# A change to a kernel

A Trainium2 kernel in raw Bass. Each change is traced through the code before it is run; then its result is given, and at the end why.

## The inputs

From the reference program:

~~~python
D_MODEL = 1024
BATCH = 1
SEQ = 512
DEPTH = 1
HEAD_DIM = 64
DSA_HEADS = 8
DSA_Q_RANK = 256
DSA_KV_RANK = 128
IDX_HEADS = 4
IDX_DIM = 64
DSA_TOPK_MAX = 256
MOBA_HEADS = 8
MOBA_BLOCK = 256
MOBA_TOPK = 3
D_FF = 2816
N_MOD = 9
DSA_Q_CHUNK = 128
MOBA_Q_CHUNK = 16
EPS = 1e-6
DSA_WIDTH = DSA_HEADS * HEAD_DIM
MOBA_WIDTH = MOBA_HEADS * HEAD_DIM
IN_SPLITS = (DSA_Q_RANK, DSA_KV_RANK, IDX_DIM, IDX_HEADS, MOBA_WIDTH, MOBA_WIDTH, MOBA_WIDTH, D_MODEL, D_MODEL)
IN_WIDTH = DSA_Q_RANK + DSA_KV_RANK + IDX_DIM + IDX_HEADS + 3 * MOBA_WIDTH + 2 * D_MODEL
kernel_name = "hybrid_dsa_moba_macaron_adaln"
_drawn_inputs = setup_inputs
def setup_inputs(seed: int = 0) -> dict:
    key = jax.random.key(seed)
    ks = jax.random.split(key, 32)
    def nrm(k, shape, scale):
        return jax.random.normal(k, shape, jnp.float32) * scale
    def gain(k, shape):
        return 1.0 + 0.02 * jax.random.normal(k, shape, jnp.float32)
    L = DEPTH
    return {
        "x": nrm(ks[0], (BATCH, SEQ, D_MODEL), 1.0),
        "c": nrm(ks[1], (BATCH, D_MODEL), 1.0),
        "w_ada": nrm(ks[2], (L, D_MODEL, N_MOD * D_MODEL), 0.1 * D_MODEL ** -0.5),
        "b_ada": nrm(ks[3], (L, N_MOD * D_MODEL), 0.01),
        "g_ffn1": gain(ks[4], (L, D_MODEL)),
        "w1_ffn1": nrm(ks[5], (L, D_MODEL, D_FF), D_MODEL ** -0.5),
        "w3_ffn1": nrm(ks[6], (L, D_MODEL, D_FF), D_MODEL ** -0.5),
        "w2_ffn1": nrm(ks[7], (L, D_FF, D_MODEL), D_FF ** -0.5),
        "g_mix": gain(ks[8], (L, D_MODEL)),
        "w_in": nrm(ks[9], (L, D_MODEL, IN_WIDTH), D_MODEL ** -0.5),
        "g_cq": gain(ks[10], (L, DSA_Q_RANK)),
        "g_ckv": gain(ks[11], (L, DSA_KV_RANK)),
        "g_kidx": gain(ks[12], (L, IDX_DIM)),
        "b_kidx": nrm(ks[13], (L, IDX_DIM), 0.01),
        "w_uq": nrm(ks[14], (L, DSA_Q_RANK, DSA_HEADS, HEAD_DIM), DSA_Q_RANK ** -0.5),
        "w_qidx": nrm(ks[15], (L, DSA_Q_RANK, IDX_HEADS, IDX_DIM), DSA_Q_RANK ** -0.5),
        "w_uk": nrm(ks[16], (L, DSA_KV_RANK, DSA_HEADS, HEAD_DIM), DSA_KV_RANK ** -0.5),
        "w_uv": nrm(ks[17], (L, DSA_KV_RANK, DSA_HEADS, HEAD_DIM), DSA_KV_RANK ** -0.5),
        "w_proj_dsa": nrm(ks[18], (L, DSA_WIDTH, D_MODEL), DSA_WIDTH ** -0.5),
        "w_proj_moba": nrm(ks[19], (L, MOBA_WIDTH, D_MODEL), MOBA_WIDTH ** -0.5),
        "w_out": nrm(ks[20], (L, D_MODEL, D_MODEL), D_MODEL ** -0.5),
        "g_ffn2": gain(ks[21], (L, D_MODEL)),
        "w1_ffn2": nrm(ks[22], (L, D_MODEL, D_FF), D_MODEL ** -0.5),
        "w3_ffn2": nrm(ks[23], (L, D_MODEL, D_FF), D_MODEL ** -0.5),
        "w2_ffn2": nrm(ks[24], (L, D_FF, D_MODEL), D_FF ** -0.5),
        "g_final": gain(ks[25], (D_MODEL,)),
    }
def setup_inputs(seed=0):
    import zlib
    import numpy as np
    out = dict(_drawn_inputs(seed))
    spreads = {}
    factors = {'g_ffn1': 2.668, 'g_ckv': 8.0, 'b_kidx': 2.989, 'g_ffn2': 7.078, 'g_final': 2.799}
    for name, (base, spread) in spreads.items():
        noise = np.random.default_rng([zlib.crc32(name.encode()), seed]).standard_normal(out[name].shape)
        drawn = base * np.exp(spread * noise) if base else spread * noise
        out[name] = __import__('jax').numpy.asarray(drawn.astype(out[name].dtype))
    for name, factor in factors.items():
        out[name] = (out[name] * factor).astype(out[name].dtype)
    return out
~~~

## The kernel

This version passes the check below. Parts that the changes do not touch are left out, as marked.

~~~python
from contextlib import ExitStack
import concourse.bass as bass
from concourse import mybir
F32 = mybir.dt.float32
F32R = mybir.dt.float32r
ALU = mybir.AluOpType
ACT = mybir.ActivationFunctionType
AX = mybir.AxisListType
P = 128
SEQ = 512
D_MODEL = 1024
D_FF = 2816
HEADS = 8
HEAD_DIM = 64
IDX_HEADS = 4
TOPK = 128
EPS = 1e-6
KD = D_MODEL // P
KF = D_FF // P
KH = KF // 2
QT = SEQ // P
HP = HEADS // 2
N_MOD = 9
RAW = 4
SPL = 2
U_UP = [0, 108]
U_DOWN = [44, 152]
U_LAT = 60
U_QKV = 64
U_GATE = 76
U_MERGE = 92
U_OUT = 100
# ... lines 33 to 40 stand in the diff
def build_layer(nc, x_in, c_in, w_ada, b_ada, g_ffn1, w1_ffn1, w3_ffn1, w2_ffn1, g_mix, w_in, g_cq, g_ckv,
                g_kidx, b_kidx, w_uq, w_qidx, w_uk, w_uv, w_proj_dsa, w_proj_moba, w_out, g_ffn2, w1_ffn2,
                w3_ffn2, w2_ffn2, g_final, out):
    ctx = ExitStack()
    with ctx:
        base = -(-nc.sbuf_base // 64) * 64
        def at(name, shape, offset, dt=F32):
            return nc.alloc_sbuf_tensor_at(name, [P] + shape, dt, offset=base + offset)
# ... lines 49 to 51 left out
        xT = at("xT", [KD, SEQ], 45056)
        h_hi = at("h_hi", [KD, SEQ], 61440, F32R)
        h_lo = at("h_lo", [KD, SEQ], 77824, F32R)
        big = 94208
        g_hi = at("g_hi", [KF, SEQ], big, F32R)
        g_lo = at("g_lo", [KF, SEQ], big + 45056, F32R)
# ... lines 58 to 64 stand in the diff
        dv = at("dv", [QT, SEQ], big + 16384)
        qi = at("qi", [2, SEQ], big + 24576)
        ki = at("ki", [SEQ], big + 28672)
# ... lines 68 to 86 left out
        s_uv = at("s_uv", [SEQ], big + 92160)
        lat_r = at("lat_r", [2, SEQ], big + 108544)
        kn = at("kn", [QT, P], big + 112640)
# ... lines 90 to 97 stand in the diff
        cols = at("cols", [P], msc + 1024)
        rows = at("rows", [P], big + 81920)
        ada_acc = at("ada_acc", [2, P], msc + 1536)
        mods = at("mods", [N_MOD * KD], msc + 2560)
        c_act = at("c_act", [KD], msc + 2880)
        a_mul = at("a_mul", [3, KD], msc + 2944)
        o_mul = at("o_mul", [3, KD], msc + 3072)
        stats = at("stats", [QT, 6], msc + 3200)
        mean = at("mean", [QT, 2], msc + 3328)
        k_rstd = at("k_rstd", [QT, 2], msc + 3392)
        widx = at("widx", [QT, IDX_HEADS], msc + 3456)
# ... lines 109 to 114 stand in the diff
            return ctx.enter_context(nc.semaphore(name))
        s_in = sem("s_in")
        s_rows = sem("s_rows")
        raw_in = [sem(f"raw_in{r}") for r in range(RAW)]
        hi_done = sem("hi_done")
        lo_done = sem("lo_done")
        unit_done = sem("unit_done")
        silu_done = sem("silu_done")
        g_done = sem("g_done")
# ... lines 124 to 150 stand in the diff
        xt_psum = sem("xt_psum")
        mod_done = sem("mod_done")
# ... lines 153 to 183 left out
        mg_y = sem("mg_y")
        yhi_done = sem("yhi_done")
# ... lines 186 to 191 stand in the diff
        def ktiles(w):
            return w.rearrange("(k p) n -> p k n", p=P)
# ... lines 194 to 197 left out
        w_ada_v = ktiles(w_ada[0])
# ... lines 199 to 203 left out
        def split(u):
            return u + 1 + RAW
# ... lines 206 to 220 left out
        def split_lo(dve, u4, j, nk):
            dve.wait_ge(hi_done, 4 * u4 + j + 1)
            nc.vector.tensor_tensor(w_lo[j % SPL][:, 0:nk * P], raw[j][:, 0:nk * P],
                                    w_hi[j % SPL][:, 0:nk * P].bitcast(F32), ALU.subtract).then_inc(lo_done, 1)
# ... lines 225 to 227 left out
        def lo_u(dve, u):
            if u < N_UNITS:
                split_lo(dve, u // 4, u % 4, nk_of(u))
        def mm3(bank, j, kk, rhs_hi, rhs_lo, start, stop):
            hi = w_hi[j % SPL][:, kk * P:(kk + 1) * P]
            lo = w_lo[j % SPL][:, kk * P:(kk + 1) * P]
            nc.tensor.matmul(ps[:, bank, :], hi, rhs_hi, start=start, stop=False)
            nc.tensor.matmul(ps[:, bank, :], hi, rhs_lo, start=False, stop=False)
            return nc.tensor.matmul(ps[:, bank, :], lo, rhs_hi, start=False, stop=stop)
        def unit(bank, j, rhs_hi, rhs_lo, nk=KD, k0=0, start=True, stop=True):
            for kk in range(nk):
# ... lines 239 to 293 stand in the diff
                    load_cols(sp, U_UP[f] + 4 * i + j, j, w_up[f][j % 2], i * (2 * P) + (j // 2) * P, 0, KD)
            with sp.Fori(0, KD // 2) as i:
                for j in range(4):
                    load_cols(sp, U_DOWN[f] + 4 * i + j, j, w_dn[f], i * (2 * P) + (j // 2) * P, (j % 2) * KH, KH)
        def pe_ada(pe, n, slot):
# ... lines 299 to 329 stand in the diff
            split_hi(act, U_UP[f] // 4 + i + (jp == 1), (2 * jp + 2) % 4, nk)
            act.wait_ge(unit_done, u + 1 + SPL)
            act.wait_ge(g_done, pair + 1)
            nc.scalar.activation(tmp[:, jp, :], ps[:, 2 * jp, :], ACT.Silu).then_inc(silu_done, 1)
            split_hi(act, U_UP[f] // 4 + i + (jp == 1), (2 * jp + 3) % 4, nk)
            act.wait_ge(g_done, pair + 1 + 2)
            nc.scalar.activation(g_hi[:, bass.ds(2 * i + jp, 1), :], tmp[:, 2 + jp:3 + jp, :],
                                 ACT.Copy).then_inc(ghi_done, 1)
            if f == 0:
# ... lines 339 to 345 stand in the diff
            for q in (2, 3):
                split_lo(dve, U_UP[f] // 4 + i + (jp == 1), (2 * jp + q) % 4, nk)
            dve.wait_ge(silu_done, pair + 1)
            dve.wait_ge(unit_done, U_UP[f] + 4 * i + 2 * jp + 2 + SPL)
            nc.vector.tensor_tensor(tmp[:, 2 + jp, :], tmp[:, jp, :], ps[:, 2 * jp + 1, :],
                                    ALU.mult).then_inc(g_done, 1)
            dve.wait_ge(ghi_done, pair + 1)
            nc.vector.tensor_tensor(g_lo[:, bass.ds(2 * i + jp, 1), :], tmp[:, 2 + jp:3 + jp, :],
                                    g_hi[:, bass.ds(2 * i + jp, 1), :].bitcast(F32), ALU.subtract).then_inc(glo_done, 1)
        def pairs(eng, f, step):
            with eng.Fori(0, KF // 2 - 1) as i:
                step(eng, f, i, 0, KD)
                step(eng, f, i, 1, KD)
            step(eng, f, KF // 2 - 1, 0, KD)
            step(eng, f, KF // 2 - 1, 1, KH)
# ... lines 361 to 369 stand in the diff
        def dve_down(dve, f):
            if f == 0:
# ... lines 372 to 396 stand in the diff
        block = ctx.enter_context(nc.Block())
        @block.sync
        def _(sp):
            for r, src in ((R_BADA, b_ada), (R_G1, g_ffn1), (R_GM, g_mix), (R_G2, g_ffn2), (R_CQ, g_cq), (R_CKV, g_ckv),
                           (R_C, c_in)):
                v = src[0].rearrange("(r n) -> r n", n=P)
                sp.dma_start(rows[r:r + v.shape[0], :], v).then_inc(s_rows, 16)
            sp.dma_start(rows[R_GF:R_GF + KD, :], g_final.rearrange("(r n) -> r n", n=P)).then_inc(s_rows, 16)
            for r, src in ((R_GK, g_kidx), (R_BK, b_kidx)):
                for half in range(2):
# ... lines 407 to 415 stand in the diff
            for q in range(4):
                load_cols(sp, U_QKV + q, q, w_in_v, QKV_COL + q * P, 0, KD)
            sp.wait_ge(unit_done, done(U_LAT - 1))
            sp.dma_start(s_uq[:], w_uq[0].rearrange("(k p) h d -> p k (h d)", p=P)).then_inc(small_in, 16)
            sp.dma_start(s_qidx[:], w_qidx[0].rearrange("(k p) h d -> p k (h d)", p=P)).then_inc(small_in, 16)
            sp.dma_start(s_uk[:], w_uk[0].rearrange("p h d -> p (h d)")).then_inc(small_in, 16)
            sp.dma_start(s_uv[:], w_uv[0].rearrange("p h d -> p (h d)")).then_inc(small_in, 16)
            with sp.Fori(0, 6) as i:
                for j in range(4):
                    load_cols(sp, U_QKV + 4 + 4 * i + j, j, w_in_v, i * (4 * P) + (QKV_COL + (4 + j) * P), 0, KD)
            for q in range(KD):
                load_unit(sp, U_MERGE + q, q % 4, w_pd_v[:, :, q * P:(q + 1) * P], w_pm_v[:, :, q * P:(q + 1) * P], KD)
# ... lines 428 to 439 stand in the diff
            pe.sem_inc(ada_used, 2)
            pe.wait_ge(s_rows, 16 * 12)
            pe.wait_ge(const_done, 2)
            nc.tensor.transpose(ps[:, B_MOD, 0:N_ROWS], rows[0:N_ROWS, :], ident[0:N_ROWS, 0:N_ROWS]).then_inc(cols_psum, 1)
            pe.wait_ge(s_in, 16 * QT)
            for k in range(KD):
                bank = (0, 1, 2, 3)[k % 4]
                if k >= 4:
                    pe.wait_ge(x_done, k - 3)
# ... lines 449 to 478 stand in the diff
            nc.tensor.matmul(ps[:, 4, :], ones[:, :], lat_sq[:, 0, :], start=True, stop=False)
            nc.tensor.matmul(ps[:, 4, :], ones[:, :], lat_sq[:, 1, :], start=False, stop=True).then_inc(lat_psum, 1)
            nc.tensor.matmul(ps[:, 6, :], ones[:, :], lat_sq[:, 2, :], start=True, stop=True).then_inc(lat_psum, 1)
            pe.wait_ge(evac, 4)
            for t in range(QT):
                last = nc.tensor.transpose(ps[:, 7, t * 68:(t + 1) * 68], kiw[0:68, t * P:(t + 1) * P], ident[0:68, 0:68])
            last.then_inc(lat_psum, 1)
# ... lines 486 to 488 left out
            for t in range(QT):
                last = nc.tensor.transpose(ps[:, 7, t * P:(t + 1) * P], kn[:, t, :], ident[:, :])
            last.then_inc(kn_psum, 1)
            pe.wait_ge(small_in, 64)
            for n in range(14):
# ... lines 494 to 496 left out
                if n < 6:
                    for r in range(2):
                        w = s_qidx[:, r, n * P:(n + 1) * P] if n < 2 else s_uq[:, r, (n - 2) * P:(n - 1) * P]
                        last = nc.tensor.matmul(ps[:, bank, :], w, cq[:, r, :], start=r == 0, stop=r == 1)
                elif n < 10:
                    last = nc.tensor.matmul(ps[:, bank, :], s_uk[:, (n - 6) * P:(n - 5) * P], ckv[:, :], start=True, stop=True)
                else:
                    last = nc.tensor.matmul(ps[:, bank, :], ckv[:, (n - 10) * P:(n - 9) * P], s_uv[:, :], start=True, stop=True)
# ... lines 505 to 508 left out
            for t in range(QT):
# ... lines 510 to 514 left out
                for hp in range(HP):
                    last = nc.tensor.transpose(ps[:, bank, hp * P:(hp + 1) * P], mvT[:, hp, t * P:(t + 1) * P], ident[:, :])
# ... lines 517 to 541 left out
            def transposes(n):
# ... lines 543 to 546 left out
                for s in range(c + 1):
                    last = nc.tensor.transpose(ps[:, B_T[n % 2], s * P:(s + 1) * P], prob[:, n % 3, s * P:(s + 1) * P], ident[:, :])
                last.then_inc(pt_psum, 1)
            def values(n):
# ... lines 551 to 556 left out
                for s in range(c + 1):
                    last = nc.tensor.matmul(ps[64 * e:64 * e + 64, B_O[pair % 2], c * P:(c + 1) * P],
# ... lines 559 to 568 left out
            for q in range(KD):
# ... lines 570 to 572 left out
                for half in range(2):
                    for kk in range(HP):
                        tile = (1 - half) * HP + kk
                        pe.wait_ge(olo_done, 2 * HP if half == 0 else HP)
                        last = mm3(2 * (q % 2) + half, q, half * HP + kk, h_hi[:, tile, :], h_lo[:, tile, :], kk == 0, kk == HP - 1)
                last.then_inc(unit_done, 1)
            for q in range(KD):
                u = U_OUT + q
                pe.wait_ge(lo_done, split(u))
                if q < 4:
                    pe.wait_ge(mg_free, 2 * KD if q >= 2 else 2 * KD - 2)
                else:
                    pe.wait_ge(x_done, 2 * KD + q - 3)
                for kk in range(KD):
                    if q == 0:
                        pe.wait_ge(ylo_done, kk + 1)
                    last = mm3(q % 4, u, kk, y_hi[:, kk, :], y_lo[:, kk, :], kk == 0, kk == KD - 1)
# ... lines 590 to 612 stand in the diff
            def copy_out(u, dst, func=ACT.Copy, scale=1.0):
                act.wait_ge(unit_done, done(u))
                nc.scalar.activation(dst, ps[:, u % 4, :], func, scale=scale).then_inc(evac, 1)
            lat = [cq[:, 0, :], cq[:, 1, :], ckv[:, :], kiw[:, :]]
            for q in range(16):
                u = U_LAT + q
# ... lines 619 to 632 left out
            for c in range(1, QT):
                for h in range(IDX_HEADS):
# ... lines 635 to 639 left out
                    nc.scalar.activation(relu[:, n % 3, 0:(c + 1) * P], ps[:, 4 + n % 3, 0:(c + 1) * P], ACT.Relu,
                                         scale=(IDX_HEADS * 64) ** -0.5).then_inc(is_relu, 1)
# ... lines 642 to 651 left out
            def exps(n):
                c = steps[n][3]
                act.wait_ge(m_done, n + 1)
                nc.scalar.activation(prob[:, n % 3, 0:(c + 1) * P], prob[:, n % 3, 0:(c + 1) * P], ACT.Exp,
                                     bias=nmax[:, n % 4, :], accum_out=psumq[:, n % 4, :]).then_inc(e_done, 1)
# ... lines 657 to 663 left out
            def o_high(pair):
                act.wait_ge(pv_done, 8 * (pair + 1))
                nc.scalar.activation(h_hi[:, pair, :], ps[:, B_O[pair % 2], :], ACT.Copy).then_inc(ohi_done, 1)
# ... lines 667 to 673 left out
            for q in range(KD):
                hi_u(act, U_MERGE + q + 2)
# ... lines 676 to 722 stand in the diff
            dve_h(dve, 1)
            for q in range(4):
                lo_u(dve, U_LAT + q + 2)
            lo_u(dve, U_QKV + 2)
            lo_u(dve, U_QKV + 3)
            dve.wait_ge(lat_psum, 1)
            nc.vector.tensor_scalar(lat_r[:, 0, :], ps[:, 4, :], 1.0 / 256, EPS, ALU.mult, ALU.add).then_inc(lat_dve, 1)
            dve.wait_ge(lat_psum, 2)
            nc.vector.tensor_scalar(lat_r[:, 1, :], ps[:, 6, :], 1.0 / 128, EPS, ALU.mult, ALU.add).then_inc(lat_dve, 1)
            dve.wait_ge(lat_psum, 3)
            nc.vector.tensor_copy(kw[:, :, :], ps[:, 7, 0:QT * 68].rearrange("p (t n) -> p t n", t=QT)).then_inc(lat_dve, 1)
# ... lines 734 to 745 left out
            for t in range(QT):
                for half in range(2):
                    last = nc.vector.tensor_scalar(kn[:, t, 64 * half:64 * half + 64], kw[:, t, 0:64], mean[:, t, 0:1],
# ... lines 749 to 844 left out
            for q in range(KD):
                lo_u(dve, U_MERGE + q + 2)
                dve.wait_ge(unit_done, done(U_MERGE + q))
                m = mrg[:, q % 2]
                nc.vector.tensor_tensor(m[:, 0, :], ps[:, 2 * (q % 2), :], gate[:, q, :], ALU.mult).then_inc(mg_free, 1)
                nc.vector.tensor_tensor(m[:, 1, :], ps[:, 2 * (q % 2) + 1, :], gate[:, KD + q, :], ALU.mult).then_inc(mg_free, 1)
                dve.wait_ge(mg_free, 2 * q + 2)
                nc.vector.tensor_tensor(m[:, 2, :], m[:, 0, :], m[:, 1, :], ALU.add).then_inc(mg_y, 1)
# ... lines 853 to 882 stand in the diff
                for r, m in enumerate((4, 2)):
                    pool.wait_ge(step, at_ + r + 1)
                    nc.gpsimd.tensor_tensor(a[:, 0:m, :], a[:, 0:m, :], a[:, m:2 * m, :], ALU.add).then_inc(step, 1)
                pool.wait_ge(step, at_ + 3)
                if wait_last is not None:
# ... lines 888 to 907 stand in the diff
            nc.gpsimd.affine_select(out=dist[:, :], in_=dist[:, :], compare_op=ALU.is_ge, fill=MASKED, base=SEQ - P,
                                    pattern=[[-1, SEQ]], channel_multiplier=1).then_inc(dist_done, 1)
            for r, src in enumerate((cq[:, 0, :], cq[:, 1, :], ckv[:, :])):
                pool.wait_ge(evac, r + 1)
                nc.gpsimd.tensor_tensor(lat_sq[:, r, :], src, src, ALU.mult).then_inc(lsq_done, 1)
            pool.wait_ge(is_acc, 3 * IDX_HEADS)
            for c in range(1, QT):
# ... lines 915 to 923 stand in the diff
def kernel(**inputs):
    import numpy as _np
# ... lines 926 to 938 left out
~~~

## The check

Each version is built for the chip and then run in the instruction-level simulator with its race detector on. The run must end, and the outputs must be finite and agree with the reference within bounds. A version can fail by a data race, a semaphore race, a deadlock, NaN or inf, wrong values, a read of memory that it has not written, or a refusal by the build. The simulator fills memory that was never written with NaN and refuses most reads of bytes that still belong to an earlier tile. The race detector takes semaphore waits and drains, with what follows from them, as order. Queue order serves between TensorE's matmuls and transposes, except in the row-tile case below; on another engine it does not order a compute instruction's write after an earlier compute instruction's read, whatever the distance. It also counts as data races, when nothing orders them, two engines on one PSUM bank and 32-partition quadrant, reads included; two matmuls from different row tiles of one tiling mode into one bank and quadrant; and two Pool instructions in which different Q7 cores both read or both write the same 16 partitions, the cores being counted from each operand's start partition. A wait on an engine's compute instruction covers its earlier compute instructions. Most reads of SBUF or PSUM bytes last written under another tensor's name are refused, padding included.

## Change 1, to the kernel above

~~~diff
--- before.py
+++ after.py
@@ -33,8 +33,9 @@
 QKV_COL = 452
 R_BADA, R_G1, R_GM, R_G2, R_GF, R_CQ, R_CKV, R_C, R_GK, R_BK = 0, 72, 80, 88, 96, 104, 106, 107, 115, 116
 N_ROWS = 117
-ADA_FIRST = 20
-ADA_DVE = 8
+ADA_FIRST = 2 * KD
+ADA_GROUPS = 4
+N_ADA = N_MOD * KD - ADA_FIRST
 MASKED = -1.0e30
 FUTURE = -3.0e38
 TAKEN = -3.3e38
@@ -58,7 +59,7 @@
         tmp = at("tmp", [4, SEQ], big + 90112)
         nrm = at("nrm", [4, SEQ], big + 81920)
         ada = at("ada", [4, KD, P], big + 98304)
-        ada0 = at("ada0", [ADA_FIRST, KD, P], big)
+        ada0 = at("ada0", [ADA_GROUPS, KD, 4 * P], big)
         x_tok = at("x_tok", [QT, D_MODEL], big + 98304)
         dq = at("dq", [HP, SEQ], big)
         dk = at("dk", [HP, SEQ], big + 8192)
@@ -90,8 +91,8 @@
         y_hi = at("y_hi", [KD, SEQ], big + 38912, F32R)
         y_lo = at("y_lo", [KD, SEQ], big + 55296, F32R)
         mrg = at("mrg", [2, 3, SEQ], big)
-        out_tok = at("out_tok", [QT, D_MODEL], big)
-        fin = at("fin", [2, SEQ], big + 16384)
+        out_tok = at("out_tok", [QT, D_MODEL], big + 98304)
+        fin = at("fin", [2, SEQ], 61440)
         msc = big + 114688
         ident = at("ident", [P], msc)
         ones = at("ones", [P], msc + 512)
@@ -109,6 +110,9 @@
         nmax = at("nmax", [4, 1], msc + 3520)
         psumq = at("psumq", [4, 1], msc + 3552)
         rsum = at("rsum", [4, 1], msc + 3584)
+        eps = at("eps", [1], msc + 3616)
+        warm = at("warm", [1], msc + 3648)
+        rtok = at("rtok", [QT], msc + 3680)
         ps = ctx.enter_context(nc.psum_tensor("ps", [P, 8, SEQ], F32))
         B_SUM, B_MOD = 4, 5
         def sem(name):
@@ -124,27 +128,24 @@
         ghi_done = sem("ghi_done")
         glo_done = sem("glo_done")
         x_done = sem("x_done")
-        sq_sem = sem("sq_sem")
+        sq_done = sem("sq_done")
+        acc_done = sem("acc_done")
         sum_done = sem("sum_done")
-        ms_done = sem("ms_done")
         sqrt_done = sem("sqrt_done")
         rstd_done = sem("rstd_done")
-        t_done = sem("t_done")
-        h32_done = sem("h32_done")
+        u_done = sem("u_done")
         hhi_done = sem("hhi_done")
         hlo_done = sem("hlo_done")
-        ada0_in = [sem(f"ada0_in{r}") for r in range(4)]
+        ada0_in = [sem(f"ada0_in{r}") for r in range(ADA_GROUPS)]
         ada_in = [sem(f"ada_in{r}") for r in range(4)]
         ada_step = sem("ada_step")
         ada_sum = sem("ada_sum")
         ada_used = sem("ada_used")
-        ada0_dve = sem("ada0_dve")
-        ada0_pool = sem("ada0_pool")
         ada0_sum = sem("ada0_sum")
         dve_ada = sem("dve_ada")
         const_done = sem("const_done")
         const_step = sem("const_step")
-        ada0_step = sem("ada0_step")
+        mod0_done = sem("mod0_done")
         cols_psum = sem("cols_psum")
         cols_done = sem("cols_done")
         cact_done = sem("cact_done")
@@ -186,6 +187,7 @@
         ylo_done = sem("ylo_done")
         fin_done = sem("fin_done")
         fin_psum = sem("fin_psum")
+        fin_tok = sem("fin_tok")
         fin_act = sem("fin_act")
         fin_dve = sem("fin_dve")
         s_out = sem("s_out")
@@ -239,55 +241,56 @@
                 last = mm3(bank, j, kk, rhs_hi[:, k0 + kk, :], rhs_lo[:, k0 + kk, :],
                            start and kk == 0, stop and kk == nk - 1)
             return last
-        def pool_square(pool, n, k):
-            pool.wait_ge(x_done, KD * n + k + 1)
-            if k == 0:
-                if n:
-                    pool.wait_ge(sum_done, n)
-                nc.gpsimd.tensor_tensor(tmp[:, 2, :], xT[:, 0, :], xT[:, 0, :], ALU.mult).then_inc(sq_sem, 1)
+        def act_square(act, n, k):
+            act.wait_ge(x_done, KD * n + k + 1)
+            if k >= 2:
+                act.wait_ge(acc_done, 6 * n + k - 1)
+            nc.scalar.activation(tmp[:, k % 2, :], xT[:, k, :], ACT.Square).then_inc(sq_done, 1)
+        def dve_square_sum(dve, n, k):
+            if not 1 <= k < KD - 1:
                 return
-            c = (2 * KD - 1) * n + 2 * k - 1
-            nc.gpsimd.tensor_tensor(tmp[:, 0, :], xT[:, k, :], xT[:, k, :], ALU.mult).then_inc(sq_sem, 1)
-            pool.wait_ge(sq_sem, c + 1)
-            nc.gpsimd.tensor_tensor(tmp[:, 2, :], tmp[:, 2, :], tmp[:, 0, :], ALU.add).then_inc(sq_sem, 1)
-            if k < KD - 1:
-                pool.wait_ge(sq_sem, c + 2)
+            dve.wait_ge(sq_done, KD * n + k + 1)
+            if k > 1:
+                dve.wait_ge(acc_done, 6 * n + k - 1)
+            nc.vector.tensor_tensor(tmp[:, 2, :], tmp[:, 2 if k > 1 else 0, :], tmp[:, k % 2, :], ALU.add)\
+                .then_inc(acc_done, 1)
         def pe_sum(pe, n):
-            pe.wait_ge(sq_sem, (2 * KD - 1) * (n + 1))
-            nc.tensor.matmul(ps[:, B_SUM, :], ones[:, :], tmp[:, 2, :], start=True, stop=True).then_inc(sum_done, 1)
+            pe.wait_ge(acc_done, 6 * (n + 1))
+            nc.tensor.matmul(ps[:, B_SUM, :], ones[:, :], tmp[:, 2, :], start=True, stop=False)
+            pe.wait_ge(sq_done, KD * (n + 1))
+            nc.tensor.matmul(ps[:, B_SUM, :], ones[:, :], tmp[:, (KD - 1) % 2, :], start=False, stop=True)\
+                .then_inc(sum_done, 1)
+        def act_warm(act, func):
+            act.wait_ge(const_done, 2)
+            nc.scalar.activation(warm[:, :], eps[:, :], func)
+        def act_sqrt(act, n):
+            act.wait_ge(sum_done, n + 1)
+            nc.scalar.activation(tmp[:, 3, :], ps[:, B_SUM, :], ACT.Sqrt, bias=eps[:, :], scale=1.0 / D_MODEL)\
+                .then_inc(sqrt_done, 1)
         def dve_rstd(dve, n):
-            dve.wait_ge(sum_done, n + 1)
-            nc.vector.tensor_scalar(tmp[:, 3, :], ps[:, B_SUM, :], 1.0 / D_MODEL, EPS, ALU.mult,
-                                    ALU.add).then_inc(ms_done, 1)
             dve.wait_ge(sqrt_done, n + 1)
             nc.vector.reciprocal(tmp[:, 3, :], tmp[:, 3, :]).then_inc(rstd_done, 1)
             dve.wait_ge(rstd_done, n + 1)
-        def act_sqrt(act, n):
-            act.wait_ge(ms_done, n + 1)
-            nc.scalar.activation(tmp[:, 3, :], tmp[:, 3, :], ACT.Sqrt).then_inc(sqrt_done, 1)
+        def dve_scaled(n, k):
+            nc.vector.scalar_tensor_tensor(nrm[:, k % 4, :], tmp[:, 3, :], a_mul[:, n, k:k + 1], xT[:, k, :],
+                                           ALU.mult, ALU.mult).then_inc(u_done, 1)
+        def dve_low(dve, n, k):
+            dve.wait_ge(hhi_done, KD * n + k + 1)
+            nc.vector.scalar_tensor_tensor(h_lo[:, k, :], nrm[:, k % 4, :], mods[:, 24 * n + k:24 * n + k + 1],
+                                           h_hi[:, k, :].bitcast(F32), ALU.add, ALU.subtract).then_inc(hlo_done, 1)
         def dve_h(dve, n):
             dve_rstd(dve, n)
-            def low(k):
-                dve.wait_ge(h32_done, KD * n + k + 1)
-                dve.wait_ge(hhi_done, KD * n + k + 1)
-                nc.vector.tensor_tensor(h_lo[:, k, :], nrm[:, 2 + k % 2, :], h_hi[:, k, :].bitcast(F32),
-                                        ALU.subtract).then_inc(hlo_done, 1)
-            for k in range(KD):
-                if k >= 2:
-                    dve.wait_ge(hhi_done, KD * n + k - 1)
-                nc.vector.tensor_tensor(nrm[:, k % 2, :], xT[:, k, :], tmp[:, 3, :], ALU.mult).then_inc(t_done, 1)
-                if k:
-                    low(k - 1)
-                dve.wait_ge(t_done, KD * n + k + 1)
-                nc.vector.tensor_scalar(nrm[:, 2 + k % 2, :], nrm[:, k % 2, :], a_mul[:, n, k:k + 1],
-                                        mods[:, 24 * n + k:24 * n + k + 1], ALU.mult, ALU.add).then_inc(h32_done, 1)
-            low(KD - 1)
+            dve_scaled(n, 0)
+            for k in range(1, KD):
+                dve_scaled(n, k)
+                dve_low(dve, n, k - 1)
+            dve_low(dve, n, KD - 1)
         def act_h(act, n):
             act_sqrt(act, n)
             for k in range(KD):
-                act.wait_ge(t_done, KD * n + k + 1)
-                nc.scalar.activation(h_hi[:, k, :], nrm[:, k % 2, :], ACT.Identity, bias=mods[:, 24 * n + k:24 * n + k + 1],
-                                     scale=a_mul[:, n, k:k + 1]).then_inc(hhi_done, 1)
+                act.wait_ge(u_done, KD * n + k + 1)
+                nc.scalar.activation(h_hi[:, k, :], nrm[:, k % 4, :], ACT.Identity,
+                                     bias=mods[:, 24 * n + k:24 * n + k + 1]).then_inc(hhi_done, 1)
         def sp_ffn(sp, f):
             with sp.Fori(0, KF // 2) as i:
                 for j in range(4):
@@ -299,31 +302,62 @@
             pe.wait_ge(ada_sum, n + 1)
             nc.tensor.matmul(ps[:, B_MOD, bass.ds(n + ADA_FIRST, 1)], ada_acc[:, slot, :], ones[:, 0:1],
                              start=True, stop=True).then_inc(ada_used, 1)
+        def pe_first_pair(pe, u, n, banks):
+            pe.wait_ge(lo_done, split(u + 1))
+            for kk in range(KD):
+                pe.wait_ge(hlo_done, KD * n + kk + 1)
+                for q in range(2):
+                    last = mm3(banks[q], u + q, kk, h_hi[:, kk, :], h_lo[:, kk, :], kk == 0, kk == KD - 1)
+                    if kk == KD - 1:
+                        last.then_inc(unit_done, 1)
         def pe_ffn(pe, f):
-            with pe.Fori(0, KF // 2) as i:
+            def up(i, j):
+                pe.wait_ge(lo_done, U_UP[f] + 4 * i + j + 1 + RAW)
+                if j % 2 == 0:
+                    pe.wait_ge(g_done, KF * f + 2 * i + j // 2 + 1)
+                unit(j, j, h_hi, h_lo).then_inc(unit_done, 1)
+            pe_first_pair(pe, U_UP[f], 2 * f, (0, 1))
+            for j in range(4):
+                if j >= 2:
+                    up(0, j)
+                if f == 0 and j:
+                    pe_ada(pe, j - 1, (j - 1) % 2)
+            with pe.Fori(1, KF // 2) as i:
                 for j in range(4):
-                    pe.wait_ge(lo_done, U_UP[f] + 4 * i + j + 1 + RAW)
-                    if j % 2 == 0:
-                        pe.wait_ge(g_done, KF * f + 2 * i + j // 2 + 1)
-                    for kk in range(KD):
-                        if j == 0:
-                            pe.wait_ge(hlo_done, KD * 2 * f + kk + 1)
-                        last = mm3(j, j, kk, h_hi[:, kk, :], h_lo[:, kk, :], kk == 0, kk == KD - 1)
-                    last.then_inc(unit_done, 1)
+                    up(i, j)
                     if f == 0:
-                        pe_ada(pe, 4 * i + j, j % 2)
-            with pe.Fori(0, KD // 2) as i:
+                        pe_ada(pe, 4 * i + j - 1, (j - 1) % 2)
+            if f == 0:
+                pe_ada(pe, 2 * KF - 1, 1)
+            def down(i, with_ada, tiles):
                 for j in range(4):
                     pe.wait_ge(lo_done, U_DOWN[f] + 4 * i + j + 1 + RAW)
                     if j % 2 == 0:
                         pe.wait_ge(g_done, KF * (f + 1) + 1)
                         pe.wait_ge(x_done, KD * (1 + 2 * f) + 2 * i + j // 2 - 1)
                     pe.wait_ge(glo_done, KF * f + KH * (j % 2 + 1))
-                    last = unit(j // 2, j, g_hi, g_lo, nk=KH, k0=KH * (j % 2), start=j % 2 == 0, stop=j % 2 == 1)
-                    last.then_inc(unit_done, 1)
-                    if f == 0 and j < 2:
-                        pe.wait_ge(mod_done, 4)
-                        pe_ada(pe, 2 * KF + 2 * i + j, j)
+                    unit(j // 2, j, g_hi, g_lo, nk=KH, k0=KH * (j % 2), start=j % 2 == 0, stop=j % 2 == 1)\
+                        .then_inc(unit_done, 1)
+                    if with_ada:
+                        pe.wait_ge(mod_done, 1)
+                        pe_ada(pe, 2 * KF + 4 * i + j, j % 2)
+                    if j in tiles:
+                        pe_token_major(pe, 2 * i + j // 2 - 1, (j // 2 + 1) % 2)
+            if f == 0:
+                with pe.Fori(0, KD // 2 - 1) as i:
+                    down(i, True, ())
+                down(KD // 2 - 1, False, ())
+            else:
+                down(0, False, (2,))
+                with pe.Fori(1, KD // 2) as i:
+                    down(i, False, (0, 2))
+                pe_token_major(pe, KD - 1, (KD - 1) % 2)
+        def pe_token_major(pe, d, slot):
+            pe.wait_ge(fin_done, d + 1)
+            pe.wait_ge(g_done, 2 * KF + 2)
+            for t in range(QT):
+                last = nc.tensor.transpose(ps[:, 2 + slot, t * P:(t + 1) * P], fin[:, slot, t * P:(t + 1) * P], ident[:, :])
+            last.then_inc(fin_psum, 1)
         def act_pair(act, f, i, jp, nk):
             u = U_UP[f] + 4 * i + 2 * jp
             pair = KF * f + 2 * i + jp
@@ -339,7 +373,8 @@
                 for j in (2 * jp, 2 * jp + 1):
                     act_ada(act, 4 * i + j + 4, j)
         def act_ada(act, n, slot):
-            act.wait_ge(ada_sum, n - 3)
+            if not isinstance(n, int) or n >= 4:
+                act.wait_ge(ada_sum, n - 3)
             act.dma_start(ada[:, slot], w_ada_v[:, :, bass.ds(n * P + ADA_FIRST * P, P)]).then_inc(ada_in[slot], 16)
         def dve_pair(dve, f, i, jp, nk):
             pair = KF * f + 2 * i + jp
@@ -361,9 +396,26 @@
         def act_down(act, f):
             for d in range(KD):
                 hi_u(act, U_DOWN[f] + 2 * d + 2)
+                if f == 0 and d < 4:
+                    act_ada(act, 2 * KF + 4 + 2 * d, (2 * d) % 4)
+                    act_ada(act, 2 * KF + 5 + 2 * d, (2 * d + 1) % 4)
+                if d == KD - 1:
+                    act_warm(act, ACT.Sqrt)
+                act_square(act, 1 + 2 * f, d)
+                if f:
+                    act_final(act, d)
                 hi_u(act, U_DOWN[f] + 2 * d + 3)
-                if f == 0 and d < 4:
-                    act_ada(act, 2 * KF + 4 + d, d)
+        def act_final(act, d):
+            if d >= 2:
+                act.wait_ge(fin_psum, d - 1)
+            nc.scalar.activation(fin[:, d % 2, :], xT[:, d, :], ACT.Copy, scale=cols[:, R_GF + d:R_GF + d + 1])\
+                .then_inc(fin_done, 1)
+            if d:
+                act_token_major(act, d - 1)
+        def act_token_major(act, d):
+            act.wait_ge(fin_psum, d + 1)
+            nc.scalar.activation(out_tok[:, :, d * P:(d + 1) * P], ps[:, 2 + d % 2, :].rearrange("p (t n) -> p t n", t=QT),
+                                 ACT.Copy).then_inc(fin_tok, 1)
         def residual(dve, n, d, bank):
             nc.vector.scalar_tensor_tensor(xT[:, d, :], ps[:, bank, :], o_mul[:, n, d:d + 1], xT[:, d, :],
                                            ALU.mult, ALU.add).then_inc(x_done, 1)
@@ -372,25 +424,26 @@
                 dve_gate(dve)
             for d in range(KD):
                 lo_u(dve, U_DOWN[f] + 2 * d + 2)
-                lo_u(dve, U_DOWN[f] + 2 * d + 3)
                 dve.wait_ge(unit_done, done(U_DOWN[f] + 2 * d + 1))
                 residual(dve, 2 * f, d, d % 2)
+                dve_square_sum(dve, 1 + 2 * f, d - 1)
+                lo_u(dve, U_DOWN[f] + 2 * d + 3)
         def dve_gate(dve):
             dve.wait_ge(ada_used, 2 + 2 * KF)
             nc.vector.tensor_tensor(mods[:, 16:24], ps[:, B_MOD, 16:24], cols[:, 16:24], ALU.add).then_inc(mod_done, 1)
-            dve.wait_ge(mod_done, 3)
+            dve.wait_ge(mod_done, 1)
             nc.vector.tensor_scalar(o_mul[:, 0, :], mods[:, 16:24], 0.5, 0.5, ALU.mult, ALU.add).then_inc(mod_done, 1)
-            dve.wait_ge(mod_done, 4)
+            dve.wait_ge(mod_done, 2)
         def dve_mods(dve):
             dve.wait_ge(ada_used, 2 + N_MOD * KD - ADA_FIRST)
             nc.vector.tensor_tensor(mods[:, 24:72], ps[:, B_MOD, 24:72], cols[:, 24:72], ALU.add).then_inc(mod_done, 1)
-            dve.wait_ge(mod_done, 5)
+            dve.wait_ge(mod_done, 3)
             nc.vector.tensor_scalar(o_mul[:, 1, :], mods[:, 40:48], 1.0, None, ALU.add).then_inc(mod_done, 1)
             nc.vector.tensor_scalar(o_mul[:, 2, :], mods[:, 64:72], 0.5, 0.5, ALU.mult, ALU.add).then_inc(mod_done, 1)
             for n, r in ((1, R_GM), (2, R_G2)):
                 nc.vector.scalar_tensor_tensor(a_mul[:, n, :], mods[:, 24 * n + 8:24 * n + 16], 1.0, cols[:, r:r + KD],
                                                ALU.add, ALU.mult).then_inc(mod_done, 1)
-            dve.wait_ge(mod_done, 9)
+            dve.wait_ge(mod_done, 7)
         steps = [(b, hp, e, c) for b in range(2) for hp in range(HP) for e in range(2) for c in range(QT)]
         NST = len(steps)
         B_S, B_T, B_O = (0, 1), (2, 3), (6, 7)
@@ -407,9 +460,11 @@
                     sp.dma_start(rows[r:r + 1, 64 * half:64 * half + 64], src).then_inc(s_rows, 16)
             for t in range(QT):
                 sp.dma_start(x_tok[:, t, :], x_in[0, t * P:(t + 1) * P, :]).then_inc(s_in, 16)
-            for r in range(4):
-                for t in range(5 * r, 5 * r + 5):
-                    sp.dma_start(ada0[:, t], w_ada_v[:, :, t * P:(t + 1) * P]).then_inc(ada0_in[r], 16)
+            for r in range(ADA_GROUPS):
+                for half in range(2):
+                    c = half * D_MODEL + r * 2 * P
+                    sp.dma_start(ada0[:, r, :, half * 2 * P:(half + 1) * 2 * P], w_ada_v[:, :, c:c + 2 * P])\
+                        .then_inc(ada0_in[r], 16)
             sp_ffn(sp, 0)
             for q in range(4):
                 load_cols(sp, U_LAT + q, q, w_in_v, q * P, 0, KD)
@@ -428,12 +483,10 @@
             for q in range(KD):
                 load_cols(sp, U_OUT + q, q % 4, w_out_v, q * P, 0, KD)
             sp_ffn(sp, 1)
-            for half in range(2):
-                for t in range(QT):
-                    sp.wait_ge(fin_act if t % 2 == 0 else fin_dve, 2 * half + t // 2 + 1)
-                    sp.dma_start(out[0, t * P:(t + 1) * P, half * 512:half * 512 + 512],
-                                 out_tok[:, t, half * 512:half * 512 + 512]).then_inc(s_out, 16)
-            sp.wait_ge(s_out, 16 * 2 * QT)
+            for t in range(QT):
+                sp.wait_ge(fin_act if t % 2 == 0 else fin_dve, t // 2 + 1)
+                sp.dma_start(out[0, t * P:(t + 1) * P, :], out_tok[:, t, :]).then_inc(s_out, 16)
+            sp.wait_ge(s_out, 16 * QT)
         @block.tensor
         def _(pe):
             pe.sem_inc(unit_done, SPL)
@@ -449,30 +502,29 @@
                 for t in range(QT):
                     last = nc.tensor.transpose(ps[:, bank, t * P:(t + 1) * P], x_tok[:, t, k * P:(k + 1) * P], ident[:, :])
                 last.then_inc(xt_psum, 1)
-            pe.wait_ge(cols_done, 1)
-            for n in range(ADA_FIRST):
-                if n < ADA_DVE:
-                    pe.wait_ge(ada0_dve, n + 1)
-                else:
-                    pe.wait_ge(ada0_pool, n + 1 - ADA_DVE)
-                last = nc.tensor.matmul(ps[:, B_MOD, n:n + 1], ada0[:, n, 0, :], ones[:, 0:1], start=True, stop=True)
-                if n == 15:
-                    last.then_inc(ada0_sum, 1)
-                    pe_sum(pe, 0)
-                    pe.wait_ge(mod_done, 1)
+            pe_sum(pe, 0)
+            for r in range(ADA_GROUPS):
+                pe.wait_ge(dve_ada, KD * (r + 1))
+                if r:
+                    pe.wait_ge(mod0_done, 3 * r)
+                for q in range(4):
+                    n = (q // 2) * KD + 2 * r + q % 2
+                    last = nc.tensor.matmul(ps[:, B_MOD, n:n + 1], ada0[:, r, KD - 1, q * P:(q + 1) * P], ones[:, 0:1],
+                                            start=True, stop=True)
+                last.then_inc(ada0_sum, 1)
+            pe.wait_ge(mod0_done, 3 * ADA_GROUPS)
             pe_ffn(pe, 0)
             pe_sum(pe, 1)
-            def single(u, first=False):
+            def single(u):
                 pe.wait_ge(lo_done, split(u))
                 if u >= U_LAT + 4:
                     pe.wait_ge(evac, u - U_LAT - 3)
                 for kk in range(KD):
-                    if first:
-                        pe.wait_ge(hlo_done, KD + kk + 1)
                     last = mm3(u % 4, u, kk, h_hi[:, kk, :], h_lo[:, kk, :], kk == 0, kk == KD - 1)
                 last.then_inc(unit_done, 1)
-            for q in range(4):
-                single(U_LAT + q, q == 0)
+            pe_first_pair(pe, U_LAT, 1, (0, 1))
+            single(U_LAT + 2)
+            single(U_LAT + 3)
             single(U_QKV)
             single(U_QKV + 1)
             pe.wait_ge(lsq_done, 3)
@@ -590,23 +642,32 @@
                 last.then_inc(unit_done, 1)
             pe_sum(pe, 2)
             pe_ffn(pe, 1)
-            pe_sum(pe, 3)
-            for k in range(KD):
-                pe.wait_ge(fin_done, k + 1)
-                for t in range(QT):
-                    last = nc.tensor.transpose(ps[:, 4 * (k // 4) + t, (k % 4) * P:(k % 4 + 1) * P],
-                                               fin[:, k % 2, t * P:(t + 1) * P], ident[:, :])
-                last.then_inc(fin_psum, 1)
+            pe.wait_ge(acc_done, 6 * 4)
+            pe.wait_ge(sq_done, KD * 4)
+            for t in range(QT):
+                nc.tensor.matmul(ps[:, B_SUM, t:t + 1], tmp[:, 2, t * P:(t + 1) * P], ones[:, 0:1], start=True, stop=False)
+                last = nc.tensor.matmul(ps[:, B_SUM, t:t + 1], tmp[:, (KD - 1) % 2, t * P:(t + 1) * P], ones[:, 0:1],
+                                        start=False, stop=True)
+            last.then_inc(sum_done, 1)
         @block.scalar
         def _(act):
             act.wait_ge(cols_done, 1)
             nc.scalar.activation(c_act[:, :], cols[:, R_C:R_C + KD], ACT.Silu).then_inc(cact_done, 1)
-            act.wait_ge(xt_psum, KD)
-            for n in range(4):
-                act.dma_start(ada[:, n], w_ada_v[:, :, (ADA_FIRST + n) * P:(ADA_FIRST + n + 1) * P]).then_inc(ada_in[n], 16)
+            for k in range(KD):
+                act.wait_ge(xt_psum, k + 1)
+                nc.scalar.activation(xT[:, k, :], ps[:, k % 4, :], ACT.Copy).then_inc(x_done, 1)
+                if k:
+                    act_square(act, 0, k - 1)
+            act_square(act, 0, KD - 1)
+            act_sqrt(act, 0)
             hi_u(act, 0)
             hi_u(act, 1)
-            act_h(act, 0)
+            for k in range(KD):
+                act.wait_ge(u_done, k + 1)
+                nc.scalar.activation(h_hi[:, k, :], nrm[:, k % 4, :], ACT.Identity, bias=mods[:, k:k + 1]).then_inc(hhi_done, 1)
+                if k == 3:
+                    for n in range(4):
+                        act_ada(act, n, n)
             pairs(act, 0, act_pair)
             act_down(act, 0)
             act_h(act, 1)
@@ -676,47 +737,59 @@
                 act.wait_ge(mg_y, q + 1)
                 nc.scalar.activation(y_hi[:, q, :], mrg[:, q % 2, 2, :], ACT.Copy).then_inc(yhi_done, 1)
             for q in range(KD):
+                if q == KD - 1:
+                    act_warm(act, ACT.Sqrt)
+                act_square(act, 2, q)
                 hi_u(act, U_OUT + q + 2)
             act_h(act, 2)
             pairs(act, 1, act_pair)
             act_down(act, 1)
-            act_sqrt(act, 3)
-            for half in range(2):
-                for t in (0, 2):
-                    act.wait_ge(fin_psum, 4 * half + 4)
-                    nc.scalar.activation(out_tok[:, t, half * 512:half * 512 + 512], ps[:, 4 * half + t, :],
-                                         ACT.Copy).then_inc(fin_act, 1)
+            act.wait_ge(sum_done, 4)
+            nc.scalar.activation(rtok[:, :], ps[:, B_SUM, 0:QT], ACT.Sqrt, bias=eps[:, :], scale=1.0 / D_MODEL)\
+                .then_inc(sqrt_done, 1)
+            act_token_major(act, KD - 1)
+            act.wait_ge(rstd_done, 4)
+            act.wait_ge(fin_tok, KD)
+            for t in (0, 2):
+                nc.scalar.activation(out_tok[:, t, :], out_tok[:, t, :], ACT.Copy, scale=rtok[:, t:t + 1]).then_inc(fin_act, 1)
         @block.vector
         def _(dve):
             dve.sem_inc(lo_done, RAW)
             dve.sem_inc(g_done, 2)
             dve.sem_inc(tk_step, 3)
+            nc.vector.memset(eps[:, :], EPS)
             nc.vector.memset(ones[:, :], 1.0).then_inc(const_done, 1)
             dve.wait_ge(cols_psum, 1)
             nc.vector.tensor_copy(cols[:, 0:N_ROWS], ps[:, B_MOD, 0:N_ROWS]).then_inc(cols_done, 1)
-            for k in range(KD):
-                dve.wait_ge(xt_psum, k + 1)
-                nc.vector.tensor_copy(xT[:, k, :], ps[:, k % 4, :]).then_inc(x_done, 1)
             dve.wait_ge(cact_done, 1)
-            n = 0
-            for t in range(ADA_DVE):
-                dve.wait_ge(ada0_in[t // 5], 80)
-                a = ada0[:, t]
-                nc.vector.tensor_tensor(a, a, c_act[:, :].unsqueeze(2).broadcast_to([P, KD, P]), ALU.mult).then_inc(dve_ada, 1)
-                for m in (4, 2, 1):
-                    n += 1
-                    dve.wait_ge(dve_ada, n)
-                    last = nc.vector.tensor_tensor(a[:, 0:m, :], a[:, 0:m, :], a[:, m:2 * m, :], ALU.add)
-                    last.then_inc(ada0_dve if m == 1 else dve_ada, 1)
-            dve.wait_ge(ada0_sum, 1)
-            nc.vector.tensor_tensor(mods[:, 0:16], ps[:, B_MOD, 0:16], cols[:, 0:16], ALU.add).then_inc(mod_done, 1)
-            dve.wait_ge(mod_done, 1)
-            nc.vector.scalar_tensor_tensor(a_mul[:, 0, :], mods[:, 8:16], 1.0, cols[:, R_G1:R_G1 + KD],
-                                           ALU.add, ALU.mult).then_inc(mod_done, 1)
-            dve.wait_ge(mod_done, 2)
-            lo_u(dve, 0)
-            lo_u(dve, 1)
-            dve_h(dve, 0)
+            for k in range(1, KD - 1):
+                dve_square_sum(dve, 0, k)
+            for r in range(ADA_GROUPS):
+                dve.wait_ge(ada0_in[r], 32)
+                nc.vector.tensor_scalar(ada0[:, r, 0, :], ada0[:, r, 0, :], c_act[:, 0:1], None, ALU.mult).then_inc(dve_ada, 1)
+                for k in range(1, KD):
+                    dve.wait_ge(dve_ada, KD * r + k)
+                    nc.vector.scalar_tensor_tensor(ada0[:, r, k, :], ada0[:, r, k, :], c_act[:, k:k + 1], ada0[:, r, k - 1, :],
+                                                   ALU.mult, ALU.add).then_inc(dve_ada, 1)
+                if r == 0:
+                    dve_rstd(dve, 0)
+                if r == 2:
+                    lo_u(dve, 0)
+                    lo_u(dve, 1)
+                dve.wait_ge(ada0_sum, r + 1)
+                k = 2 * r
+                nc.vector.tensor_tensor(mods[:, KD + k:KD + k + 2], ps[:, B_MOD, KD + k:KD + k + 2], cols[:, KD + k:KD + k + 2],
+                                        ALU.add).then_inc(mod0_done, 1)
+                nc.vector.tensor_tensor(mods[:, k:k + 2], ps[:, B_MOD, k:k + 2], cols[:, k:k + 2], ALU.add).then_inc(mod0_done, 1)
+                dve.wait_ge(mod0_done, 3 * r + 1)
+                nc.vector.scalar_tensor_tensor(a_mul[:, 0, k:k + 2], mods[:, KD + k:KD + k + 2], 1.0,
+                                               cols[:, R_G1 + k:R_G1 + k + 2], ALU.add, ALU.mult).then_inc(mod0_done, 1)
+                dve.wait_ge(mod0_done, 3 * r + 3)
+                for kk in range(k, k + 2):
+                    dve_scaled(0, kk)
+                    if kk:
+                        dve_low(dve, 0, kk - 1)
+            dve_low(dve, 0, KD - 1)
             pairs(dve, 0, dve_pair)
             dve_down(dve, 0)
             dve_mods(dve)
@@ -853,30 +926,25 @@
                 dve.wait_ge(yhi_done, q + 1)
                 nc.vector.tensor_tensor(y_lo[:, q, :], m[:, 2, :], y_hi[:, q, :].bitcast(F32), ALU.subtract).then_inc(ylo_done, 1)
             for q in range(KD):
-                lo_u(dve, U_OUT + q + 2)
                 dve.wait_ge(unit_done, done(U_OUT + q))
                 residual(dve, 1, q, q % 4)
+                dve_square_sum(dve, 2, q - 1)
+                lo_u(dve, U_OUT + q + 2)
             dve_h(dve, 2)
             pairs(dve, 1, dve_pair)
             dve_down(dve, 1)
-            dve_rstd(dve, 3)
-            for k in range(KD):
-                if k >= 2:
-                    dve.wait_ge(fin_psum, k - 1)
-                nc.vector.scalar_tensor_tensor(fin[:, k % 2, :], xT[:, k, :], cols[:, R_GF + k:R_GF + k + 1], tmp[:, 3, :],
-                                               ALU.mult, ALU.mult).then_inc(fin_done, 1)
-            for half in range(2):
-                for t in (1, 3):
-                    dve.wait_ge(fin_psum, 4 * half + 4)
-                    nc.vector.tensor_copy(out_tok[:, t, half * 512:half * 512 + 512], ps[:, 4 * half + t, :]).then_inc(fin_dve, 1)
+            dve.wait_ge(sqrt_done, 4)
+            nc.vector.reciprocal(rtok[:, :], rtok[:, :]).then_inc(rstd_done, 1)
+            dve.wait_ge(rstd_done, 4)
+            dve.wait_ge(fin_tok, KD)
+            for t in (1, 3):
+                nc.vector.tensor_scalar(out_tok[:, t, :], out_tok[:, t, :], rtok[:, t:t + 1], None, ALU.mult).then_inc(fin_dve, 1)
         @block.gpsimd
         def _(pool):
             nc.gpsimd.memset(ident[:, :], 1.0).then_inc(const_step, 1)
             pool.wait_ge(const_step, 1)
             nc.gpsimd.affine_select(out=ident[:, :], in_=ident[:, :], compare_op=ALU.is_equal, fill=0.0, base=0,
                                     pattern=[[-1, P]], channel_multiplier=1).then_inc(const_done, 1)
-            for k in range(KD):
-                pool_square(pool, 0, k)
             def column_tile(a, last_out, step, at_, wait_last=None):
                 nc.gpsimd.tensor_tensor(a, a, c_act[:, :].unsqueeze(2).broadcast_to([P, KD, P]), ALU.mult)\
                     .then_inc(step, 1)
@@ -888,20 +956,16 @@
                     pool.wait_ge(*wait_last)
                 return nc.gpsimd.tensor_tensor(last_out, a[:, 0, :], a[:, 1, :], ALU.add)
             pool.wait_ge(cact_done, 1)
-            for t in range(ADA_DVE, ADA_FIRST):
-                pool.wait_ge(ada0_in[t // 5], 80)
-                column_tile(ada0[:, t], ada0[:, t, 0, :], ada0_step, 3 * (t - ADA_DVE)).then_inc(ada0_pool, 1)
             def chunk(i, n, j, arrival):
                 pool.wait_ge(ada_in[j], arrival)
                 column_tile(ada[:, j], ada_acc[:, j % 2, :], ada_step, 3 * n, (ada_used, n + 1)).then_inc(ada_sum, 1)
             with pool.Fori(0, KF // 2) as i:
                 for j in range(4):
                     chunk(i, 4 * i + j, j, 16 * i + 16)
-            for d in range(KD):
-                if d % 2 == 0:
-                    for n in (2 * KF + d, 2 * KF + d + 1):
-                        chunk(0, n, n % 4, 16 * (n // 4) + 16)
-                pool_square(pool, 1, d)
+            with pool.Fori(0, KD // 2 - 1) as i:
+                for j in range(4):
+                    chunk(i, 2 * KF + 4 * i + j, j, 16 * i + (16 * KF // 2 + 16))
+            pool.wait_ge(x_done, 2 * KD)
             nc.gpsimd.iota(dist[:, :], pattern=[[1, SEQ]], base=P - SEQ, channel_multiplier=-1,
                            allow_small_or_imprecise_dtypes=True).then_inc(dist_done, 1)
             pool.wait_ge(dist_done, 1)
@@ -915,9 +979,6 @@
                 d = score[:, c - 1, c * P:(c + 1) * P]
                 nc.gpsimd.affine_select(out=d, in_=d, compare_op=ALU.is_ge, fill=FUTURE, base=0, pattern=[[-1, P]],
                                         channel_multiplier=1).then_inc(causal_done, 1)
-            for n in (2, 3):
-                for k in range(KD):
-                    pool_square(pool, n, k)
 _INS = ["x", "c", "w_ada", "b_ada", "g_ffn1", "w1_ffn1", "w3_ffn1", "w2_ffn1", "g_mix", "w_in", "g_cq", "g_ckv",
         "g_kidx", "b_kidx", "w_uq", "w_qidx", "w_uk", "w_uv", "w_proj_dsa", "w_proj_moba", "w_out", "g_ffn2",
         "w1_ffn2", "w3_ffn2", "w2_ffn2", "g_final"]
~~~

### Trace

1. The hunks in order.
   - Constants: `ADA_FIRST` 20 to 16, `ADA_GROUPS = 4`.
   - Buffers: `ada0` is [4,8,512]; `out_tok` goes to big+98304; `fin` goes to 61440; `eps`, `warm`, `rtok` are new at msc+3616..3696.
   - Semaphores: `sq_done`, `acc_done`, `u_done`, `mod0_done`, `fin_tok` are new.
   - Squares move from Pool to ACT and sums to DVE; sqrt reads bank 4 directly.
   - `nrm` becomes four slots of scaled x.
   - PE: `pe_first_pair`, shifted `pe_ada`, `pe_token_major` into banks 2 and 3.
   - ACT: ada DMAs, `act_final`. DVE: lo splits reordered, `mod_done` renumbered.
   - SP: ada0 loads, output stores. ACT evacuates xT. Pool keeps the ada chunks.

2. Space. msc is 94208+114688 = 208896. The end moves from +3600 (212496) to +3696 (212592). About 208 KiB leaves about 200 bytes above the printed end, with `base` unprinted. Growth is 96 bytes. `rsum` ends at 3600, below `eps` at 3616.

3. Square ring: does `tmp[k % 2]` get overwritten too early? Sum k=1 reads slots 0 and 1 (`acc_done` 1). Square 2 waits 6n+1, square 3 waits 6n+2, square 7 waits 6n+6, whose sum k=6 needs only `sq_done` 7. Each wait covers the slot's reader, and there is no cycle. Sums run for k=1..6, six per n, and square 7 goes to PE from slot 1. PE waits 6(n+1) and 8(n+1). Totals 24 and 32 match the tail.

4. Alias of slot 1. `tmp[1]` is big+92160, exactly `s_uv`. SP loads `s_uv` after `done(U_LAT - 1)`, yet ACT square 7 and `pe_sum(pe, 1)` use slot 1 after that unit. Is the DMA ordered? Before it SP runs `load_cols` for units 64..67. Loading 67 reuses raw[3], read by `split_lo` of unit 63. The body of `load_cols` is left out, but `lo_done` is preloaded with RAW, fitting a wait of u+1 = 68, and the slot needs that reader finished. The lo of 63 stands after `dve_h(dve, 1)`, hence after the `sum_done` 2 chain. On the printed placement the DMA follows PE's read. The address of `dist` is left out; Pool still waits `x_done` 16, and `dist` cannot share `s_uv`'s bytes as both live on.

5. The nrm ring on DVE. `dve_scaled(k)` writes the slot that `dve_low(k-4)` read on the same engine, where queue order does not serve. Before scaled k, low k-2 waits `hhi_done` k-1. ACT's instruction there waited `u_done` k-1, from scaled k-2, issued after low k-4. That covers it. Low k reads its slot through `hhi_done` k+1, itself behind `u_done` k+1. The arithmetic is rstd*a*x, plus mods, minus h_hi: correct.

6. Start-up. `x_done` 1..8 now comes from ACT, later ones from DVE, all ordered behind the first eight. PE's `x_done` k-3 guards banks 0..3. `eps` is set before `ones` on DVE, and `sum_done` orders it for ACT; `act_warm` waits `const_done` 2. For r=0, `dve_ada` goes 1..8; `dve_rstd` needs sqrt, which needs only squares and sums, already issued. PE r=1 waits `mod0_done` 3, so bank 5 is not shared. The last wait is 12. Column n = 8*half+2r+q%2 matches DMA column half*1024+256r. ACT's hi splits precede its h loop, and DVE's lo 0 and 1 sit at r=2, so neither waits on the first pair.

7. Ada counts. 72-16 = 56 chunks. Up phase: PE runs n=0,1,2 at i=0, then 4i-1..4i+2, finally 43 in slot 1. Down phase: three trips, 44..55. ACT loads 0..3, 4..47, then 48..55 at d=0..3. At d=1, n=51 waits `ada_sum` 48, needing chunk 47, which waits `ada_used` 48 and thus matmul 45, after down unit 1, already met through residual 0. At d=3, n=55 waits 52: chunk 51 needs matmul 49 after unit 5, whose splits were issued at d=1. Pool arrivals are 192, 208, 224. `dve_gate` waits 46 and PE waits `mod_done` 1 before matmul 44; `dve_mods` waits 58. Increments 1..7 fit the waits 1,2,3,7. `ada` overlays `x_tok` only after ACT's `xt_psum` 8.

8. Down order. DVE d does lo(2d+2), residual d, sum d-1, lo(2d+3); PE needs lo(2d+1), issued at d-1. ACT square d needs sum d-1, issued right after residual d. In the output projection, lo(q+2) after residual q leaves q+1 already split. No cycle.

9. Token-major tail. After unit 2d PE transposes tile d-1: i=0 gives tile 0, slot 0; i=2 gives tile 3 in slot 1 and tile 4 in slot 0; after the loop tile 7, slot 1. Does tile d overwrite a bank still being read? `fin_done` d+1 comes from an activation issued after `act_token_major(d-2)`, so the bank is free. ACT's rewrite of `fin` waits `fin_psum` d-1, covering tile d-2. `g_done` 46 equals 2+44, freeing banks 2 and 3. ACT's copy of tile d-2 at iteration d-1 needs only unit 2(d-1), so hi(2d+1) is not blocked.

10. Moved buffers. `fin` lies over h_hi[0:2]; its first write follows residual 0 of the last down phase, after all up matmuls. `out_tok` spans 98304..114688, beyond `tmp` and below msc; ada, lat_r and kn are finished. All eight column blocks are written under that name before the `fin_tok` 8 readers scale rows.

11. Final scale. PE's four [128,1] groups in bank 4 are consecutive, so clearing bits disturbs no open sum, as the Trainium skill's PSUM page describes for `first_mm`. Token sums land on the token's partition. `sqrt_done` and `rstd_done` each reach 3+1 = 4. Rows 0,2 come from ACT and 1,3 from DVE, counts 1,2 each; `s_out` 64 is four DMAs.

12. First pair. Units u and u+1 accumulate in banks 0 and 1, separate zero regions, with `unit_done` raised in order. Earlier bank readers are covered by `hlo_done` from DVE and ACT's share in it. U_LAT = 60 gives bank 0, matching `u % 4`.

13. Weighing. The riskiest new access is slot 1 of `tmp` against the `s_uv` load; the load of unit 67, held behind unit 63's lo split, closes it. Remaining doubt lies in left-out addresses and the ACT Copy with a per-partition scale. No printed line yields a fault, so a pass is forecast.

Verdict before the run: it passes the check (chance of passing: 77 in 100).

### Result

The version passed the check.

## Why change 1 passed

A near version failed with a data race:

~~~text
RaceCondition: Single-core race (core 0)
READ(out_tok_97) without proper synchronization with prior op WRITE(out_tok_97) which is Activation instruction #591, but this READ is only synchronized with Activation instructions through #590.
Prior Instruction I-4755 : ACT Activation wait:S[fin_psum]>=8 out=[dt.float32@out_tok_97_set+896:[[4096, 128], [1024, 4], [1, 128]]] in=[dt.float32@ps_set+1536:[[4096, 128], [1, 512]], 0, 1, 0] func=ActivationFunctionType.Copy  update:S[fin_tok]++1
[cut]
~~~

From that version to this one:

~~~diff
--- before.py
+++ after.py
@@ -750,4 +750,5 @@
             act_token_major(act, KD - 1)
             act.wait_ge(rstd_done, 4)
+            act.wait_ge(fin_tok, KD)
             for t in (0, 2):
                 nc.scalar.activation(out_tok[:, t, :], out_tok[:, t, :], ACT.Copy, scale=rtok[:, t:t + 1]).then_inc(fin_act, 1)
~~~

The place most easily broken is the last in-place scaling of `out_tok` on ACT. `act_token_major` writes column block d and raises `fin_tok`. Block 7 is written by `act_token_major(act, KD - 1)`, issued after the `rtok` Sqrt and just before the scaling loop, which reads `out_tok[:, t, :]` whole.

`act.wait_ge(rstd_done, 4)` does not cover that write. DVE's reciprocal waits `sqrt_done` 4, raised by the Sqrt one instruction before block 7. The wait that does cover it is `act.wait_ge(fin_tok, KD)`: eight increments, all from this one function.

The near version lacks only that line. Its message names the prior write: offset 896 = 7*128, `ps_set+1536` = bank 3, `wait:S[fin_psum]>=8`, Activation #591. The order reached only #590, which fits the Sqrt. The reader is not printed. It is likely ACT's copy for t = 0, because the printed DVE code keeps its own `dve.wait_ge(fin_tok, KD)`.

The deciding rule, from the check and the message, is that ACT queue order does not make an earlier ACT write visible to a later ACT read. The Trainium skill's VectorE page reports stale same-engine reads without a semaphore, one of them a ScalarE accumulator output used as the next op's `scale`. This exact pair on a chip was not run.

The trace in hindsight. The forecast was right. Step 10 decided it: all eight column blocks are complete before the `fin_tok` 8 readers. It did not say that the reader and the last writer share ACT's queue, nor that `rstd_done` stops one instruction short. Step 13 ranked the `s_uv` overlap as riskiest instead.

Step 4 rested on the left-out body of `load_cols` and on a guess about the address of `dist`. The simulator pass settles both for the checker, along with step 13's doubt about the ACT Copy with a per-partition scale. Step 9's `g_done` 46 and step 11's totals of 4 and 64 recount correctly.

To carry over. When an epilogue is changed to rescale a buffer in place, check that the reader's waits or an explicit drain cover the last writer, even on the same ACT queue. A chain through another engine covers only the instructions up to the one that fed it.
